# A change to a kernel

A Trainium2 kernel in raw Bass. Each change is traced through the code before it is run; then its result is given, and at the end why.

## The inputs

From the reference program:

~~~python
D_MODEL = 1024
BATCH = 1
SEQ = 512
DEPTH = 2
DEC_BATCH = 8
DEC_SEQ = 4
PAST_LEN = 2048
PAGE_SIZE = 128
HEAD_DIM = 64
N_HEADS_A = 6
D_A = N_HEADS_A * HEAD_DIM
D_B = 384
N_BLOCKS_B = 6
BLOCK_B = D_B // N_BLOCKS_B
N_HEADS_C = 4
DK_C = 64
DV_C = 64
D_C = N_HEADS_C * DV_C
D_MIX = D_A + D_B + D_C
DILATED_CONFIGS = ((128, 1), (512, 4), (2048, 16))
MAX_WINDOW = 2048
LOCAL_BLK = 128
CONV_W = 4
LRU_C = 8.0
MLSTM_CHUNK = 128
D_FF = 2816
D_PLE = 256
EPS = 1e-6
NEG = -1e30
SPLIT_SIZES = (D_A, D_A, D_A, D_B, D_B, D_C, D_C, D_C, D_C, N_HEADS_C, N_HEADS_C)
SPLIT_IDX = tuple(int(s) for s in np.cumsum(SPLIT_SIZES)[:-1])
N_IN = int(sum(SPLIT_SIZES))
kernel_name = "hybrid_dilated_rglru_mlstm_step"
~~~

The reference program's inputs, by name, type and shape:

~~~text
x_prompt: float32 [1, 512, 1024]
x_sample: float32 [8, 4, 1024]
cache_k: float32 [2, 8, 2048, 6, 64]
cache_v: float32 [2, 8, 2048, 6, 64]
state_conv: float32 [2, 8, 3, 384]
state_h: float32 [2, 8, 384]
state_C: float32 [2, 8, 4, 64, 64]
state_n: float32 [2, 8, 4, 64]
state_m: float32 [2, 8, 4]
p_prompt: float32 [2, 1, 512, 256]
p_sample: float32 [2, 8, 4, 256]
g_f1_pre: float32 [2, 1024]
w_f1_gate: float32 [2, 1024, 2816]
w_f1_up: float32 [2, 1024, 2816]
w_f1_down: float32 [2, 2816, 1024]
g_f1_post: float32 [2, 1024]
g_mix_pre: float32 [2, 1024]
w_in: float32 [2, 1024, 2952]
conv_w: float32 [2, 4, 384]
conv_b: float32 [2, 384]
w_rg_a: float32 [2, 6, 64, 64]
b_rg_a: float32 [2, 384]
w_rg_x: float32 [2, 6, 64, 64]
b_rg_x: float32 [2, 384]
lru_lambda: float32 [2, 384]
b_mlstm_i: float32 [2, 4]
b_mlstm_f: float32 [2, 4]
g_out_a: float32 [2, 384]
g_out_b: float32 [2, 384]
g_out_c: float32 [2, 256]
w_out: float32 [2, 1024, 1024]
g_mix_post: float32 [2, 1024]
g_f2_pre: float32 [2, 1024]
w_f2_gate: float32 [2, 1024, 2816]
w_f2_up: float32 [2, 1024, 2816]
w_f2_down: float32 [2, 2816, 1024]
g_f2_post: float32 [2, 1024]
g_ple_pre: float32 [2, 1024]
w_ple_gate: float32 [2, 1024, 1024]
w_ple_proj: float32 [2, 256, 1024]
g_ple_post: float32 [2, 1024]
~~~

## The kernel

This version passes the check below. Parts that the changes do not touch are left out, as marked.

~~~python
import numpy as np
from contextlib import ExitStack
import concourse.bass as bass
from concourse import mybir
F32 = mybir.dt.float32
F32R = mybir.dt.float32r
ALU = mybir.AluOpType
ACT = mybir.ActivationFunctionType
EXP_LN = "natural_log_exp_and_others"
P = 128
DEPTH, D, SEQ, NB, NT = 2, 1024, 512, 8, 4
TOK = SEQ + NB * NT
HALF = TOK // 2
DFF, HD, HA, HC, DB, DPLE = 2816, 64, 6, 4, 384, 256
KT = D // P
FT = DFF // P
# ... lines 17 to 30 left out
CH_IN = CH_D1 + C_DOWN
CH_OUT = CH_IN + C_IN
# ... lines 33 to 39 left out
X_F1, X_D1, X_IN, X_OB = CH_F1, CH_D1, CH_IN, CH_OUT
# ... lines 41 to 46 left out
A_BLOCKS = DB // P
B_BLOCKS = KT - A_BLOCKS
# ... lines 49 to 58 left out
RING = 4
# ... lines 60 to 69 left out
N_F1, N_MIX, N_OUT, N_F2, N_PLE = 0, 2 * KT, 4 * KT, 5 * KT, 7 * KT
# ... lines 71 to 85 left out
    def __init__(self, sem, per_layer, unit=1):
        self.sem, self.per, self.unit = sem, per_layer, unit
# ... lines 88 to 101 left out
def build(nc, I, O):
    x_in, weights, par, rgw, consts, pe_in = I["x"], I["weights"], I["par"], I["rgw"], I["consts"], I["pe"]
    ctx = ExitStack()
    with ctx:
        base = (nc.sbuf_base + 63) // 64 * 64
        here = [base]
        def place(name, shape, dt=F32, at=None):
            size = int(np.prod(shape[1:])) * 4
            offset = here[0] if at is None else at
            if at is None:
                here[0] += (size + 31) // 32 * 32
                assert here[0] <= nc.sbuf_usable_end, (name, here[0], nc.sbuf_usable_end)
            return nc.alloc_sbuf_tensor_at(name, shape, dt, offset=offset), offset, offset + (size + 31) // 32 * 32
        x, _, _ = place("x", [P, KT, 2, HALF])
        xh, a_xh, _ = place("xh", [P, KT, 2, HALF], F32R)
        xl, a_xl, e_xl = place("xl", [P, KT, 2, HALF], F32R)
        hh, a_h, _ = place("hh", [P, FT, 2, HALF], F32R)
        hl, _, e_h = place("hl", [P, FT, 2, HALF], F32R)
        raw, _, _ = place("raw", [P, 2, 8 * P])
        wh, a_wh, _ = place("wh", [P, RING, 8 * P], F32R)
        wl, a_wl, _ = place("wl", [P, RING, 8 * P], F32R)
        act_out, a_e, _ = place("act_out", [P, 2, 2, HALF])
        r1, a_r, _ = place("r1", [P, 2, HALF])
        r2, _, _ = place("r2", [P, 2, HALF])
        sq, a_sq, _ = place("sq", [P, 2, 2, HALF])
        acc, _, _ = place("acc", [P, 2, HALF])
        con, _, _ = place("con", [P, CON])
        pc2, _, _ = place("pc", [P, DEPTH, NPAR])
        dc2, _, _ = place("dc", [P, DEPTH, ND])
        sp, _, _ = place("sp", [P, DEPTH, 5, 4])
        stat, _, _ = place("stat", [P, 5, 4])
        rg, _, _ = place("rg", [P, 2, 3, P])
        y_ff, _, _ = place("y_ff", [P, KT, 2, HALF], at=a_xl)
        xl_y, _, _ = place("xl_y", [P, 3, 2, HALF], at=a_xl + 5 * TOK * 4)
        z, _, a = place("z", [P, NZ, TOK], at=a_h)
        z2 = z[:].rearrange("p k (h n) -> p k h n", h=2)
        zr, _, _ = place("z_split", [P, NZ, 2, HALF], F32R, at=a_h)
        a_kv = a
        kv, _, e = place("kv", [P, 2, 4, KV_HALF], at=a_kv)
        assert e <= e_h
        y_z, _, e = place("y_z", [P, KT, 2, HALF], at=a_h)
        sqx, _, e = place("sqx", [P, KT, 2, HALF], at=a_h + ZQ * TOK * 4)
        assert e <= e_h
# ... lines 145 to 150 stand in the diff
        bv, _, e = place("bv", [P, 3, TOK], at=e)
        xs, _, e = place("xs", [P, 3, NB, 7], at=e)
        h0, _, e = place("h0", [P, 3, NB], at=e)
        ht, _, e_b = place("ht", [P, 3, NB], at=e)
        vb = [place(f"vb_{i}", [32, 2, NB, HD], at=a)[0] for i, a in enumerate((a_e, a_sq))]
        lf, _, e = place("lf", [HC, TOK], at=a_e)
        br, _, e = place("br", [HC, TOK], at=e)
        gr_, _, e = place("gr_", [HC, TOK], at=a_r)
        gg, _, e = place("gg", [HC, TOK], at=a_sq)
        mt, _, e = place("mt", [HC, TOK], at=e)
        dw, _, e = place("dw", [HC, TOK], at=e)
        fb, _, e = place("fb", [HC, TOK], at=a_kv)
        wi, _, e = place("wi", [P, 2, TOK], at=e)
        em, _, e = place("em", [P, 2, TOK], at=e)
        wt, _, e = place("wt", [P, HC, P], at=e)
        at_, _, e = place("at", [P, HC, P], at=e)
        gc, _, e = place("gc", [P, 5, HC], at=e)
        hc, _, e = place("hc", [P, 2, TOK], at=e)
        kw, _, e = place("kw", [P, HC, HD], at=e)
        dn, _, e = place("dn", [P, 2, P], at=e)
        assert e <= a_kv + 16 * KV_HALF
        qw, _, e = place("qw", [P, 2, TOK], at=a_kv + 16 * KV_HALF)
        kc, _, e = place("kc", [P, 5, HC * HD], at=e)
        va, _, e = place("va", [P, 5, HC, HD + 1], at=e)
        assert e >= e_b
        cs, _, e = place("cs", [P, NB, 2, HD + 1], at=e)
        cp, _, e = place("cp", [P, 2, HD + 1], at=e)
        sel2, _, _ = place("sel2", [HC, 2 * P], at=e)
        kws, _, e = place("kws", [32, HC, HD], at=e)
        wsel, _, e = place("wsel", [32, HC], at=e)
        bm, _, e = place("bm", [32, NB], at=e)
        mp, _, e = place("mp", [HC, 8], at=e)
        m0, _, e = place("m0", [HC, NB], at=e)
        assert e <= a_kv + 32 * KV_HALF
        mo, _, e = place("mo", [HC, 1 + NB], at=a_kv + 32 * KV_HALF)
        sb_, _, e = place("sb", [P, NSB], at=e)
        assert e <= e_h, (e, e_h)
        vt, _, e = place("vt", [P, 4, 384], at=a_xh)
        vs, _, e = place("vs", [KEYS_NEW, 2, 384], at=e)
        pp, _, e = place("pp", [P, 4, SEQ], at=e)
        so, _, _ = place("so", [P, 384], at=e)
        sample_mask, _, e = place("sample_mask", [P, KS], at=e)
        qbd, _, e = place("qbd", [P, NB, 3, 32], at=e)
        pts, _, e = place("pts", [P, 8, P], at=e)
        assert e <= a_xl + 5 * TOK * 4, (e, a_xl)
        counts, _, _ = place("counts", [P, SEQ], at=a_xh)
        ptp = [place(f"ptp_{i}", [P, 2, 4, P], at=a)[0] for i, a in enumerate((a_e, a_sq))]
        ps_, _, _ = place("psm", [P, KS], at=a_r)
        ge, _, e = place("ge", [P, 3, TOK], at=a_sq)
        xh_sq, _, _ = place("xh_sq", [P, 3, 2, HALF], at=a_xh + 3 * TOK * 4)
        gr, _, _ = place("gr", [P, 2, HALF], at=a_kv)
        sample_counts, _, _ = place("sample_counts", [P, KS], at=a_r)
        psum = ctx.enter_context(nc.psum_tensor("psum", [P, 8, 512], F32))
        def T(i):
            return psum[:, 2 * i:2 * i + 2, 0:HALF]
        x_stat = psum[:, 2:6, HALF:HALF + HALF // 2]
        quarters = lambda v: v.rearrange("p (q n) -> p q n", q=4)
        b_stat = ((psum[:, 5, 0:HALF], slice(0, HALF)),
                  (psum[:, 6, HALF:HALF + HALF // 2], slice(HALF, HALF + HALF // 2)),
                  (psum[:, 7, HALF:HALF + HALF // 2], slice(HALF + HALF // 2, TOK)))
        Y_FF, Y_Z = ([v[:, k] for k in range(KT)] for v in (y_ff, y_z))
        Y_OUT = [xl_y[:, k] for k in range(3)] + [z2[:, k] for k in Y_TILES]
        def column(L, c):
            return pc2[:, L, c:c + 1]
        ident, ones, blk = con[:, K_ID:K_ID + P], con[:, K_ONE:K_ONE + P], con[:, K_BLK:K_BLK + P]
        prompt_mask = con[:, K_PADD:K_PADD + SEQ]
# ... lines 217 to 225 stand in the diff
        const_loaded = signal("const_loaded", 0, 16)
        x_loaded = [signal(f"x_loaded_{i}", 0, 16) for i in range(4)]
        counts_loaded = signal("prompt_counts_loaded", 0, 16)
        counts_ready = signal("prompt_counts_ready", 0)
        counts_log = signal("prompt_logs_ready", 0)
        par_loaded = signal("par_loaded", 0, 16)
        rg_loaded = signal("recurrent_weights_loaded", 1, 16)
        pe_loaded = signal("pe_loaded", 1, 16)
        mask_loaded = signal("masks_loaded", 2, 16)
        sb_loaded = signal("branch_state_loaded", 2, 16)
        sc_loaded = signal("memory_state_loaded", 1, 16)
        m0_loaded = signal("memory_max_loaded", 1, 16)
        kv_loaded = [[signal(f"kv_loaded_{h}_{j}", 4, 16) for j in range(4)] for h in range(2)]
        z_stored = signal("kv_rows_stored", 2, 16)
        sel_loaded = signal("pair_rows_loaded", 1, 16)
        sb_stored = signal("branch_state_stored", 1, 16)
        sc_stored = signal("memory_state_stored", 3, 16)
        x_stored = signal("x_stored", 0, 16)
        sq_ready = signal("y_square_ready", SQ_AT[4])
        sq_added = signal("y_square_added", ADD_AT[4])
        stat_done = signal("y_mean_square_done", 8)
        r1_ready = signal("post_rstd_ready", 8)
        yn_ready = signal("normed_y_ready", 8 * KT)
        xn_ready = signal("x_ready", 8 * KT)
# ... lines 250 to 255 left out
        nl_ready = signal("stage_input_lo_ready", 9 * KT)
# ... lines 257 to 320 left out
        pt_done = signal("probs_transposed", 24)
        pt_ready = signal("probs_token_major", 24)
        o_done = signal("attention_out_done", PAIRS)
        o_ready = signal("attention_out_ready", PAIRS)
        smx_ready = signal("sample_row_max_ready", 2)
        se_ready = signal("sample_exp_ready", 2)
        sp_done = signal("sample_probs_ready", 2)
        spt_done = signal("sample_probs_transposed", 4)
        spt_ready = signal("sample_probs_token_major", 4)
        so_copied = signal("sample_out_copied", 2)
        so_turned = signal("sample_out_turned", 2)
        so_ready = signal("sample_out_ready", 2)
        q_ready = signal("q_blocks_ready", 1)
        qz_ready = signal("q_blocks_zeroed", 1)
        kv_used = signal("kv_used", 8)
        fill_done = signal("early_half_done", KT)
        fill_ready = signal("early_half_ready", 2 * KT)
        part_done = signal("out_tile_done", KT // 2)
        gs_ready = signal("group_square_ready", 8)
        gst_done = signal("group_mean_done", 4)
        gr_ready = signal("group_rstd_ready", 4)
        block = ctx.enter_context(nc.Block())
        @block.sync
# ... lines 344 to 351 stand in the diff
                    if X_OB <= c < X_OA:
                        dst, src = raw[:, G % 2, 0:B_BLOCKS * P], weights[at, :, A_BLOCKS * P:]
                    elif X_OA <= c < X_F2:
# ... lines 355 to 370 stand in the diff
                    while next_chunk < L * X_ALL + c:
                        load(next_chunk)
# ... lines 373 to 378 stand in the diff
                    sy.wait_ge(used.sem, used.at(L, X_D1))
                    sy.dma_start(counts[:], consts[:, K_PMUL:K_PMUL + SEQ]).then_inc(counts_loaded.sem, 16)
                load_to(X_IN + 5)
                sy.wait_ge(used.sem, used.at(L, X_IN))
                sy.dma_start(xs[:, :, :, 0:3], I["sconv"][L]).then_inc(sb_loaded.sem, 16)
                sy.dma_start(h0[:], I["sh"][L]).then_inc(sb_loaded.sem, 16)
                sy.dma_start(m0[:], I["sm"][L]).then_inc(m0_loaded.sem, 16)
                sy.dma_start(sel2[:], consts[0:HC, K_SEL2:K_SEL2 + 2 * P]).then_inc(sel_loaded.sem, 16)
                sy.dma_start(cs[:], I["sc"][L]).then_inc(sc_loaded.sem, 16)
                load_to(X_IN + 22)
                sy.wait_ge(b_done.sem, b_done.at(L, 1))
                sy.dma_start(O["sb"][L], sb_[:, :]).then_inc(sb_stored.sem, 16)
                sy.wait_ge(z_ready.sem, z_ready.at(L, 18))
                sy.dma_start(O["v"][L], z[:, ZV:ZV + 3, :]).then_inc(z_stored.sem, 16)
                load_to(X_IN + 24)
                sy.wait_ge(z_ready.sem, z_ready.at(L, 21))
                sy.dma_start(O["k"][L], z[:, ZK:ZK + 3, :]).then_inc(z_stored.sem, 16)
                load_to(X_OB + 5)
                sy.wait_ge(used.sem, used.at(L, X_OB))
                sy.dma_start(sample_mask[:], consts[:, K_SADD:K_SADD + KS]).then_inc(mask_loaded.sem, 16)
                sy.wait_ge(z_ready.sem, z_ready.at(L, NZ))
                sy.dma_start(sample_counts[:], consts[:, K_SMUL:K_SMUL + KS]).then_inc(mask_loaded.sem, 16)
                for m in range(8):
# ... lines 402 to 417 left out
                    if m == 1 or m >= 4:
                        load_to(X_OB + (6 if m == 1 else m + 3))
                load_to(X_D2 + 5)
                sy.wait_ge(used.sem, used.at(L, X_D2))
                sy.dma_start(pe_raw[:], pe_in[L]).then_inc(pe_loaded.sem, 16)
                load_to(X_ALL + 2)
# ... lines 424 to 431 left out
        def _(pe):
            def block3(t, G, b, rh, rl, first, last):
                w_h, w_l = wh[:, G % RING, b * P:(b + 1) * P], wl[:, G % RING, b * P:(b + 1) * P]
# ... lines 435 to 438 left out
                return ins
            def tile(t, G, ahead_of={}):
                pe.wait_ge(lo.sem, G + 1)
                for k in range(KT):
                    if k in ahead_of:
                        ahead_of[k]()
                    ins = block3(t, G, k, xh[:, k], xl[:, k], k == 0, k == KT - 1)
                ins.then_inc(used.sem, 1)
            def half_block(t, G, b, rh, rl, h, first, last):
                w_h, w_l = wh[:, G % RING, b * P:(b + 1) * P], wl[:, G % RING, b * P:(b + 1) * P]
                for n, (w, r) in enumerate(((w_h, rh), (w_h, rl), (w_l, rh))):
                    ins = pe.matmul(T(t)[:, h, :], w, r[:, h, :], start=first and n == 0, stop=last and n == 2)
                return ins
            def y_mean_square(L, m, h):
                pe.wait_ge(sq_added.sem, sq_added.at(L, add_count(m, KT - 2, h)))
                pe.matmul(T(0)[:, h, :], ones, acc[:, h, :], start=True, stop=False)
                pe.wait_ge(sq_ready.sem, sq_ready.at(L, tile_count(m, KT - 1, h)))
                pe.matmul(T(0)[:, h, :], ones, sq[:, 1, h, :], start=False, stop=True).then_inc(stat_done.sem, 1)
            def x_mean_square(L, hq):
                if L == 0 and hq == 0:
                    pe.wait_ge(const_loaded.sem, 16)
                pe.wait_ge(sx_added.sem, sx_added.at(L, 3 * hq + 3))
                four = quarters(acc[:].rearrange("p h n -> p (h n)"))
# ... lines 462 to 469 stand in the diff
                        pe.wait_ge(nl_ready.sem, nl_ready.at(L, q + h * KT + k + 1))
                        for t in range(3):
                            if h == 0 and k == 0:
                                pe.wait_ge(lo.sem, G + t + 1)
                            ins = half_block(t, G + t, k, xh[:, k], xl[:, k], h, k == 0, k == KT - 1)
                            if h and k == KT - 1:
                                ins.then_inc(used.sem, 1)
                pe.wait_ge(lo.sem, G + 4)
                for k in range(KT):
                    if k == 6:
                        if copied is not None:
                            pe.wait_ge(t_copied.sem, t_copied.at(L, copied + 2))
                        x_mean_square(L, hq)
                    ins = block3(3, G + 3, k, xh[:, k], xl[:, k], k == 0, k == KT - 1)
                ins.then_inc(used.sem, 1)
            def gate_up(L, s):
                G = L * X_ALL + (X_F1, X_F2)[s]
                first_tiles(L, (N_F1, N_F2)[s], G, (0, 2)[s], copied=2 * s)
                n = s * FT
                for j in range(4):
                    if j == 0:
                        pe.wait_ge(t_copied.sem, t_copied.at(L, 2 * s + 1))
                    elif j == 1:
# ... lines 493 to 498 left out
                with pe.Fori(0, FT // 2 - 2) as f:
                    for j in range(4):
                        freed = gate_ready if j % 2 == 0 else h_ready
                        pe.wait_ge(freed.sem, freed.at(L, n + 2 + j // 2 + 1) + f * 2)
                        pe.wait_ge(lo.sem, (G + 8 + j + 1) + f * 4)
                        for k in range(KT):
                            ins = block3(j, G + j, k, xh[:, k], xl[:, k], k == 0, k == KT - 1)
                        ins.then_inc(used.sem, 1)
            def down(L, s):
                c = L * X_ALL + (X_D1, X_D2)[s]
                n = (s + 1) * FT
                for d in range(KT):
# ... lines 511 to 518 left out
                    for p in range(3):
                        pe.wait_ge(lo.sem, c + 1)
# ... lines 521 to 527 left out
                for h in range(2):
                    k = 0
                    for p in range(3):
                        if h == 0:
                            pe.wait_ge(lo.sem, c + p + 1)
                        for b in range(DOWN_BLOCKS[p]):
                            if h and k == 5:
                                y_mean_square(L, 2 * s, 0)
                            ins = half_block(3, c + p, b, hh[:, k], hl[:, k], h, k == 0, k == FT - 1)
# ... lines 537 to 553 left out
            def mix_tensor(pe, L):
                G = L * X_ALL + X_IN
                def turn_c(t):
                    r, cols = (slice(0, P), slice(t * P, (t + 1) * P)) if t < 4 else (slice(0, 32), slice(SEQ, TOK))
# ... lines 558 to 562 left out
                def turn_v(n):
# ... lines 564 to 568 left out
                    if n < 4:
                        r, cols = slice(0, P), slice(n * P, (n + 1) * P)
                    else:
                        at = SEQ + KEYS_NEW * (n - 4)
                        r, cols = slice(0, KEYS_NEW), slice(at, at + KEYS_NEW)
# ... lines 574 to 583 left out
                def group_mean_b():
                    for k in range(3):
# ... lines 586 to 588 left out
                        for dst, cols in b_stat:
                            ins = pe.matmul(dst, ones, z[:, ZXB + k, cols], start=(k == 0), stop=(k == 2))
# ... lines 591 to 625 left out
                def qk(t):
# ... lines 627 to 630 left out
                    for c in range(2):
                        for p in range(2):
                            r = slice(HD * p, HD * p + HD)
# ... lines 634 to 636 left out
                def read_piece(t, c, den):
                    n = P if t < 4 else 32
                    half = [slice(HD * p, HD * p + HD) for p in range(2)]
# ... lines 640 to 687 left out
                def sample_update(c):
# ... lines 689 to 692 left out
                    for p in range(2):
                        r, w = slice(HD * p, HD * p + HD), kws[:, 2 * c + p, :]
# ... lines 695 to 734 left out
                half_rows = [slice(HD * p, HD * p + HD) for p in range(2)]
                def fill(u, bank):
                    d, h = u // 2, u % 2
                    G = L * X_ALL + X_OB + d
                    if u == 0:
                        pe.wait_ge(nl_ready.sem, nl_ready.at(L, N_OUT + B_BLOCKS))
                    elif u <= FILL_END:
                        pe.wait_ge(fill_ready.sem, fill_ready.at(L, u))
                    if h == 0:
                        pe.wait_ge(lo.sem, G + 1)
                    for n, (k, l, m) in enumerate(EARLY):
                        w_h, w_l = (v[:, G % RING, n * P:(n + 1) * P] for v in (wh, wl))
# ... lines 747 to 822 left out
                def sample_values(g, half):
# ... lines 824 to 829 left out
                    for kb in range(7):
                        lo_, hi_ = max(kb * 384, half * KV_HALF), min((kb + 1) * 384, (half + 1) * KV_HALF)
                        if lo_ >= hi_:
                            continue
                        for j in range(4):
                            rr = slice(32 * j, 32 * j + 32)
# ... lines 836 to 838 left out
                    if half:
                        for j in range(4):
                            rr = slice(32 * j, 32 * j + 32)
# ... lines 842 to 887 left out
            def out_a(L):
# ... lines 889 to 892 left out
                for k in range(A_BLOCKS):
                    pe.wait_ge(nl_ready.sem, nl_ready.at(L, n + k + 1))
                    for t in range(3):
                        if k == 0:
                            pe.wait_ge(lo.sem, G + t // 2 + 1)
                            if t == 2:
                                pe.wait_ge(fill_ready.sem, fill_ready.at(L, 2 * KT))
                        ins = block3(t, G + t // 2, t % 2 * A_BLOCKS + k, xh[:, k], xl[:, k], k == 0, k == A_BLOCKS - 1)
                        if k == A_BLOCKS - 1:
                            done(ins, t)
                pe.wait_ge(lo.sem, G + 2)
                for k in range(A_BLOCKS):
                    ins = block3(3, G + 1, A_BLOCKS + k, xh[:, k], xl[:, k], k == 0, k == A_BLOCKS - 1)
                done(ins, 3)
                for h in range(2):
                    for d in range(4, KT):
                        if h == 0:
                            pe.wait_ge(lo.sem, G + d // 2 + 1)
                            pe.wait_ge(y_ready.sem, y_ready.at(L, tile_count(1, d - 4, 0)))
                        for k in range(A_BLOCKS):
                            ins = half_block(d % 4, G + d // 2, d % 2 * A_BLOCKS + k, xh[:, k], xl[:, k], h, k == 0,
# ... lines 914 to 921 left out
            for L in range(DEPTH):
# ... lines 923 to 938 left out
                for d in range(KT):
                    c = G + X_PJ + d // 4
                    pe.wait_ge(lo.sem, c + 1)
                    if d < 3:
                        pe.wait_ge(y_ready.sem, y_ready.at(L, tile_count(2, 5 + d, 1)))
                    else:
                        pe.wait_ge(pj_ready.sem, pj_ready.at(L, d - 2))
                    for k in range(2):
                        ins = block3(1 + d % 3, c, d % 4 * 2 + k, ph[:, k], pl[:, k], k == 0, k == 1)
                    ins.then_inc((used if d % 4 == 3 else pj_done).sem, 1)
                    if d == 1:
                        y_mean_square(L, 2, 1)
                pe.wait_ge(pj_ready.sem, pj_ready.at(L, KT))
                first_tiles(L, N_PLE, G + X_PG, 3)
                for d in range(4, KT):
                    pe.wait_ge(pg_ready.sem, pg_ready.at(L, d - 3))
                    if d < KT - 1:
                        tile(d % 4, G + X_PG + d)
                pe.wait_ge(lo.sem, G + X_PG + KT)
                for h in range(2):
                    for k in range(KT):
                        ins = half_block(3, G + X_PG + KT - 1, k, xh[:, k], xl[:, k], h, k == 0, k == KT - 1)
                    ins.then_inc((used if h else tail_done).sem, 1)
                y_mean_square(L, 3, 0)
                y_mean_square(L, 3, 1)
                steps.end()
        @block.scalar
        def _(act):
# ... lines 967 to 977 stand in the diff
                dst, src = (sq[:, k % 2], src) if h is None else (sq[:, k % 2, h], src[:, h])
                act.activation(dst, src, ACT.Square).then_inc(sq_ready.sem, 1)
            def post_rstd(L, m, h):
                act.wait_ge(stat_done.sem, stat_done.at(L, 2 * m + h + 1))
                steps.link(act.activation(r1[:, h], T(0)[:, h, :], ACT.Ln, bias=EPS, scale=1.0 / D))
                act.activation(r1[:, h], r1[:, h], ACT.Exp, scale=-0.5).then_inc(r1_ready.sem, 1)
            def pre_rstd(L, hq):
                four = quarters(r2[:].rearrange("p h n -> p (h n)"))
                act.wait_ge(xstat_done.sem, xstat_done.at(L, hq + 1))
                steps.link(act.activation(four, x_stat, ACT.Ln, bias=EPS, scale=1.0 / D))
                act.activation(r2[:], r2[:], ACT.Exp, scale=-0.5).then_inc(r2_ready.sem, 1)
# ... lines 989 to 999 stand in the diff
                    act.wait_ge(used.sem, G + t + 1)
                    act.copy(dst, T(t)).then_inc(t_copied.sem, 1)
                split(G + 4)
                split(G + 5)
                pre_rstd(L, (0, 2)[s])
                act.preload_act_table(ACT.Silu)
                for f in range(FT):
                    t = s * FT + f
                    act.wait_ge(gate_ready.sem, gate_ready.at(L, t + 1))
                    act.activation(act_out[:, f % 2], act_out[:, f % 2], ACT.Silu).then_inc(silu_ready.sem, 1)
                    split(G + 2 * f + 5 if f else G + 6)
                    act.wait_ge(h_ready.sem, h_ready.at(L, t + 1))
                    act.copy(hh[:, f], act_out[:, f % 2]).then_inc(hh_ready.sem, 1)
                    if 0 < f < FT - 1:
                        split(G + 2 * f + 6)
                act.preload_act_table_set(EXP_LN)
            def out_tiles(L, m, y, c):
                for d in range(KT - 1):
                    split(c + d * 3 + RING)
                    split(c + d * 3 + 1 + RING)
                    act.wait_ge(y_ready.sem, y_ready.at(L, tile_count(m, d, 0)))
                    square(L, m, d, y[d])
                    split(c + d * 3 + 2 + RING)
# ... lines 1023 to 1046 left out
            def group_rstd(L, n, dst, t, width):
                act.wait_ge(gst_done.sem, gst_done.at(L, n))
                steps.link(act.activation(dst, t, ACT.Ln, bias=EPS, scale=1.0 / width))
                act.activation(dst, dst, ACT.Exp, scale=-0.5).then_inc(gr_ready.sem, 1)
            def early_hi(L, n):
                act.wait_ge(n_ready.sem, n_ready.at(L, n + 1))
                act.copy(zr[:, EARLY[n][2]], z2[:, EARLY[n][1]]).then_inc(nh_ready.sem, 1)
# ... lines 1054 to 1078 left out
            def mix_scalar(L):
# ... lines 1080 to 1114 left out
                for t in range(5):
                    r = slice(0, P) if t < 4 else slice(0, 32)
                    act.wait_ge(tm_done.sem, tm_done.at(L, t + 1))
                    act.mul(kc[r, t, :], psum[r, 4 + t % 4, 0:256], SCALE)
                    act.copy(va[r, t, :, 0:HD],
# ... lines 1120 to 1122 left out
                for w, dst in enumerate((wi, em)):
                    for c in range(2):
                        act.wait_ge(wb_done.sem, wb_done.at(L, 2 * w + c + 1))
                        act.activation(dst[:, c, :].rearrange("p (h n) -> p h n", h=2), T(2 + c), ACT.Exp,
# ... lines 1127 to 1130 left out
                for t in range(4):
# ... lines 1132 to 1136 left out
                    if t == 2:
                        flat = acc[:].rearrange("p h n -> p (h n)")
                        act.wait_ge(gst_done.sem, gst_done.at(L, 1))
                        for src, cols in b_stat:
                            ins = act.activation(flat[:, cols], src, ACT.Ln, bias=EPS, scale=1.0 / DB)
# ... lines 1142 to 1151 left out
                def group_rstd_c(n, src, dst):
                    act.wait_ge(gst_done.sem, gst_done.at(L, n))
                    steps.link(act.activation(dst, src, ACT.Ln, bias=EPS, scale=1.0 / HD))
                    act.activation(dst, dst, ACT.Exp, scale=-0.5).then_inc(gr_ready.sem, 1)
# ... lines 1156 to 1160 left out
                def copy_v(n):
                    act.wait_ge(tm_done.sem, tm_done.at(L, 6 + n))
                    b = (2, 3, 5)[n % 3]
                    if n < 4:
                        act.copy(vt[:, n, :], psum[:, b, 0:384]).then_inc(tm_ready.sem, 1)
                    else:
                        act.copy(vs[:, n - 4, :], psum[0:KEYS_NEW, b, 0:384]).then_inc(tm_ready.sem, 1)
# ... lines 1168 to 1171 left out
                def copy_turned(g):
                    for q in range(2):
# ... lines 1174 to 1176 left out
                        src = psum[:, 2 + q, :].rearrange("p (k n) -> p k n", n=P)
                        if q == 0:
                            act.copy(pts[:, 0:4, :], src).then_inc(spt_ready.sem, 1)
                        else:
                            act.copy(pts[:, 4:7, :], src[:, 0:3, :])
                            act.copy(pts[0:KEYS_NEW, 7, :], src[0:KEYS_NEW, 3, :]).then_inc(spt_ready.sem, 1)
                for i in range(STEPS_A):
# ... lines 1184 to 1198 left out
                    if i >= FILL_STEP:
# ... lines 1200 to 1205 left out
                        act.copy(Y_OUT[d][:, h, :], psum[:, 7, 0:HALF]).then_inc(fill_ready.sem, 1)
# ... lines 1207 to 1210 left out
                    if 1 <= i < PAIRS + 1:
# ... lines 1212 to 1215 left out
                        for p in range(2):
                            u = 2 * j + p
                            act.wait_ge(pt_done.sem, pt_done.at(L, u + 1))
                            act.copy(ptp[j % 2][:, p, 0:n, :],
                                     psum[:, 4 + p, 0:n * P].rearrange("p (k n) -> p k n", n=P)) \
                               .then_inc(pt_ready.sem, 1)
                    if i == 1:
                        act.wait_ge(mk_ready.sem, mk_ready.at(L, 1))
                        act.activation(sample_counts[:], sample_counts[:], ACT.Ln).then_inc(ml_ready.sem, 1)
                    for g in range(2):
                        if i == S_MAX[g]:
                            act.wait_ge(smx_ready.sem, smx_ready.at(L, g + 1))
                            act.activation(ps_[:, :], ps_[:, :], ACT.Exp, scale=SCALE, bias=stat[:, 4, 1:2],
                                           accum_out=stat[:, 4, 2:3]).then_inc(se_ready.sem, 1)
                        if g and i == S_TURN[g]:
                            copy_turned(g)
                act.wait_ge(o_ready.sem, o_ready.at(L, PAIRS))
                act.wait_ge(so_ready.sem, so_ready.at(L, 2))
                act.wait_ge(sc_stored.sem, sc_stored.at(L, 3))
                for k in range(3):
                    act.activation(xh_sq[:, k], z2[:, ZV + k], ACT.Square).then_inc(gs_ready.sem, 1)
                split(G + KT + 1)
                group_rstd(L, 4, gr[:], T(0), DB)
                for k in range(A_BLOCKS):
                    act.wait_ge(n_ready.sem, n_ready.at(L, B_BLOCKS + k + 1))
                    act.copy(xh[:, k], act_out[:, k % 2]).then_inc(nh_ready.sem, 1)
                split(G + KT + 2)
                split(G + KT + 3)
# ... lines 1244 to 1259 stand in the diff
                if L == 0:
                    first_x()
                gate_up(L, 0)
                if L == 0:
                    act.wait_ge(counts_ready.sem, 1)
                    act.activation(counts[:], counts[:], ACT.Ln).then_inc(counts_log.sem, 1)
                c = G + X_D1
                out_tiles(L, 0, Y_FF, c)
                half_square(L, 0, KT - 1, Y_FF, 0)
                post_rstd(L, 0, 0)
                split(c + 21 + RING)
                enter(L, 1, L, 0, 0, [0])
                split(c + 22 + RING)
                enter(L, 1, L, 0, 0, range(1, 4))
                half_square(L, 0, KT - 1, Y_FF, 1)
                enter(L, 1, L, 0, 0, [4, 5])
                post_rstd(L, 0, 1)
                enter(L, 1, L, 0, 0, [6, 7])
                split(c + 23 + RING)
                enter(L, 1, L, 0, 1, range(KT))
                split(G + X_IN + 4)
                pre_rstd(L, 1)
                mix_scalar(L)
# ... lines 1283 to 1286 left out
                act.copy(ph[:], pe_raw[:]).then_inc(p_ready.sem, 1)
                c = G + X_D2
                out_tiles(L, 2, Y_FF, c)
                def embedding(d):
# ... lines 1291 to 1294 left out
                    act.copy(y_z[:, d], T(1 + d % 3)).then_inc(pj_ready.sem, 1)
# ... lines 1296 to 1327 left out
                        ple_square(d - 1)
                for h in range(2):
                    act.wait_ge(pg_ready.sem, pg_ready.at(L, KT + h))
                    act.activation(act_out[:, 1, h], act_out[:, 1, h], ACT.Sigmoid).then_inc(sg_ready.sem, 1)
                    if h:
                        act.preload_act_table_set(EXP_LN)
                    else:
                        ple_square(KT - 2)
                    act.wait_ge(ye_ready.sem, ye_ready.at(L, KT + h))
                    square(L, 3, KT - 1, y_z[:, KT - 1], h)
                post_rstd(L, 3, 0)
                if L + 1 < DEPTH:
                    enter(L + 1, 0, L, 3, 0, [0])
                post_rstd(L, 3, 1)
                if L + 1 < DEPTH:
                    enter(L + 1, 0, L, 3, 0, range(1, 4))
                    split(G + X_PG + KT - 1 + RING)
                    enter(L + 1, 0, L, 3, 0, range(4, KT))
                    enter(L + 1, 0, L, 3, 1, range(KT))
                steps.end()
        @block.vector
        def _(ve):
            def weight_lo(*chunks):
                for G in chunks:
# ... lines 1352 to 1358 stand in the diff
                part = lambda v: v if h is None else v[:, h]
                if i == 1:
                    a = sq[:, 0]
                else:
                    ve.wait_ge(sq_added.sem, sq_added.at(L, add_count(m, i - 1, h)))
                    a = part(acc[:])
                ve.tensor_tensor(part(acc[:]), a, part(sq[:, i % 2]), ALU.add).then_inc(sq_added.sem, 1)
            def join(L, m, y, g, h, ks, Ln=None, q=None, g_pre=None):
                def lo_part(k):
                    ve.wait_ge(nh_ready.sem, nh_ready.at(Ln, q + h * KT + k + 1))
                    ve.scalar_tensor_tensor(xl[:, k, h], x[:, k, h], column(Ln, g_pre + k), xh[:, k, h].bitcast(F32),
                                            ALU.mult, ALU.subtract).then_inc(nl_ready.sem, 1)
                n = (2 * m + h) * KT
                ve.wait_ge(r1_ready.sem, r1_ready.at(L, 2 * m + h + 1))
                def scaled(k):
                    ve.scalar_tensor_tensor(y[k][:, h], y[k][:, h], g[:, k:k + 1], r1[:, h], ALU.mult, ALU.mult) \
                      .then_inc(yn_ready.sem, 1)
                for k in ks:
                    if k == 0:
                        scaled(0)
                    if k < KT - 1:
                        scaled(k + 1)
                    ve.wait_ge(yn_ready.sem, yn_ready.at(L, n + k + 1))
                    ve.tensor_tensor(x[:, k, h], x[:, k, h], y[k][:, h], ALU.add).then_inc(xn_ready.sem, 1)
# ... lines 1383 to 1386 left out
            def x_squares(L, hq, *ahead):
                ve.wait_ge(sx_ready.sem, sx_ready.at(L, 2 * (hq + 1) * KT))
                n = 3 * hq
                for i, (dst, a, b) in enumerate(((sqx[:, 0:4], sqx[:, 0:4], sqx[:, 4:8]),
# ... lines 1391 to 1394 left out
                    ve.tensor_tensor(dst, a, b, ALU.add).then_inc(sx_added.sem, 1)
                weight_lo(*ahead)
                ve.wait_ge(r2_ready.sem, r2_ready.at(L, hq + 1))
            def gate_up(L, s):
                c = (X_F1, X_F2)[s]
# ... lines 1400 to 1516 left out
            def early_lo(L, n):
                _, l, m = EARLY[n]
                ve.wait_ge(nh_ready.sem, nh_ready.at(L, N_OUT + n + 1))
                ve.tensor_tensor(zr[:, l], z2[:, l], zr[:, m].bitcast(F32), ALU.subtract).then_inc(nl_ready.sem, 1)
# ... lines 1521 to 1525 left out
            def mix_vector(L):
# ... lines 1527 to 1606 left out
                for t in range(4):
                    c = slice(t * P, (t + 1) * P)
# ... lines 1609 to 1616 left out
                for t in range(4):
                    c = slice(t * P, (t + 1) * P)
                    e = slice((t + 1) * P - 1, (t + 1) * P)
# ... lines 1620 to 1627 left out
                for t in range(4):
                    c = slice(t * P, (t + 1) * P)
# ... lines 1630 to 1670 left out
                def denominator(t):
                    n = P if t < 4 else 32
                    c = slice(t * P, t * P + n)
# ... lines 1674 to 1677 left out
                def memory_out(t):
                    n = P if t < 4 else 32
                    c = slice(t * P, t * P + n)
# ... lines 1681 to 1683 left out
                def update(t):
# ... lines 1685 to 1687 left out
                    for p in range(2):
                        r = slice(HD * p, HD * p + HD)
# ... lines 1690 to 1716 left out
                product(0, slice(0, SEQ))
# ... lines 1718 to 1724 left out
                product(1, slice(SEQ, TOK))
# ... lines 1726 to 1754 left out
                for i in range(STEPS_A):
# ... lines 1756 to 1779 left out
                    if i == 1:
# ... lines 1781 to 1786 left out
                        for c in range(3):
                            for p in range(2):
                                r = slice(HD * p, HD * p + HD)
# ... lines 1790 to 1799 left out
                    for g in range(2):
                        if i == S_OUT[g]:
                            ve.wait_ge(so_turned.sem, so_turned.at(L, g + 1))
                            for c in range(3):
                                for p in range(2):
                                    r = slice(HD * p, HD * p + HD)
# ... lines 1806 to 1840 left out
                    ve.tensor_copy(Y_OUT[d][:, h, :], psum[:, 7 - (u - FILL_END), 0:HALF]).then_inc(fill_ready.sem, 1)
                def normed(k):
                    if k >= 2:
                        ve.wait_ge(nl_ready.sem, nl_ready.at(L, N_OUT + B_BLOCKS + k - 1))
                    ve.scalar_tensor_tensor(act_out[:, k % 2], z2[:, ZV + k], group_gain(L, k), gr[:],
                                            ALU.mult, ALU.mult).then_inc(n_ready.sem, 1)
                def lo_part(k):
                    ve.wait_ge(nh_ready.sem, nh_ready.at(L, N_OUT + B_BLOCKS + k + 1))
                    ve.tensor_tensor(xl[:, k], act_out[:, k % 2], xh[:, k].bitcast(F32), ALU.subtract) \
                      .then_inc(nl_ready.sem, 1)
                evac(FILL_END)
                weight_lo(L * X_ALL + X_OA + 1)
                ve.wait_ge(gr_ready.sem, gr_ready.at(L, 4))
                normed(0)
                normed(1)
                evac(FILL_END + 1)
                lo_part(0)
                normed(2)
                lo_part(1)
                evac(FILL_END + 2)
                lo_part(2)
                weight_lo(L * X_ALL + X_OA + 2, L * X_ALL + X_OA + 3)
            ve.memset(sp[:], 0.0).then_inc(prep_steps.sem, 1)
            ve.wait_ge(prep_steps.sem, 1)
# ... lines 1865 to 1873 stand in the diff
                weight_lo(2 + h)
            for L in range(DEPTH):
                steps = Steps(ve, dve_steps, L)
                G = L * X_ALL
                x_squares(L, 0, G + X_F1 + RING, G + X_F1 + RING + 1)
                gate_up(L, 0)
                if L == 0:
                    prepare()
                out_tiles(L, 0, Y_FF, G + X_D1)
                last_half(L, 0, Y_FF, G + X_D1, 0)
                g, to_mix = dc2[:, L, D_HALF1:D_HALF1 + 8], (L, N_MIX, G_MIXPRE)
                c = G + X_D1 + 3 * (KT - 1) + RING
                join(L, 0, Y_FF, g, 0, [0], *to_mix)
                weight_lo(c)
                join(L, 0, Y_FF, g, 0, [1], *to_mix)
                weight_lo(c + 1)
                join(L, 0, Y_FF, g, 0, [2, 3], *to_mix)
                last_half(L, 0, Y_FF, G + X_D1, 1)
                join(L, 0, Y_FF, g, 0, range(4, KT), *to_mix)
                weight_lo(c + 2)
                join(L, 0, Y_FF, g, 1, range(KT), *to_mix)
                x_squares(L, 1, G + X_IN + RING)
                mix_vector(L)
# ... lines 1897 to 1952 left out
                to_f1 = (L + 1, N_F1, G_F1PRE) if L + 1 < DEPTH else ()
# ... lines 1954 to 1960 left out
        def _(po):
            for L in range(DEPTH):
# ... lines 1963 to 1969 left out
                def value_blocks(c):
# ... lines 1971 to 1976 left out
                    for p in range(2):
                        src = va[0:32, 4, 2 * c + p:2 * c + p + 1, 0:HD].to_broadcast([32, NB, HD])
                        ins = from_block(vb[c][:, p], src, [[-NT, NB], [0, HD]])
# ... lines 1980 to 2039 left out
def lay_out(i):
# ... lines 2041 to 2049 left out
    for l in range(DEPTH):
# ... lines 2051 to 2061 left out
        part = [s[:, splits[n]:splits[n + 1]] for n in range(11)]
        q, k, v, xb, gb, qc, kc, vc, oc, ic, fc = part
# ... lines 2064 to 2071 left out
    out["weights"] = w.reshape(-1, P, 8 * P)
# ... lines 2073 to 2134 left out
~~~

## The check

Each version is built for the chip and then run in the instruction-level simulator with its race detector on. The run must end, and the outputs must be finite and agree with the reference within bounds. A version can fail by a data race, a semaphore race, a deadlock, NaN or inf, wrong values, a read of memory that it has not written, or a refusal by the build. The simulator fills memory that was never written with NaN and refuses most reads of bytes that still belong to an earlier tile.

## Change 1, to the kernel above

~~~diff
--- before.py
+++ after.py
@@ -145,6 +145,7 @@
         ph, _, _ = place("ph", [P, 2, 2, HALF], F32R, at=a_e)
         pl, _, _ = place("pl", [P, 2, 2, HALF], F32R, at=a_xh + 6 * TOK * 4)
         pe_raw, _, _ = place("pe_raw", [P, 2, 2, HALF], at=a_xh + 6 * TOK * 4)
+        raw_first, _, _ = place("raw_first", [P, 2, 8 * P], at=a_h)
         xc, _, e = place("xc", [P, 3, TOK], at=a_kv)
         gt, _, e = place("gt", [P, 3, 2, TOK], at=e)
         av, _, e = place("av", [P, 3, TOK], at=e)
@@ -217,9 +218,12 @@
         def width(G):
             c = G % X_ALL
             return (B_BLOCKS if X_OB <= c < X_OA else 2 * A_BLOCKS if X_OA <= c < X_F2 else KT) * P
+        def raw_of(G):
+            return raw_first[:, G % 2] if G in (2, 3) else raw[:, G % 2]
         def signal(name, per_layer, unit=1):
             return Signal(ctx.enter_context(nc.semaphore(name)), per_layer, unit)
         loaded = [signal(f"chunk_loaded_{s}", X_ALL // 2, 16) for s in range(2)]
+        first_loaded = [signal(f"first_chunk_loaded_{s}", 0, 16) for s in range(2)]
         hi = signal("chunk_hi_ready", X_ALL)
         lo = signal("chunk_lo_ready", X_ALL)
         used = signal("chunk_used", X_ALL)
@@ -344,8 +348,8 @@
         def _(sy):
             def load(G):
                 if G < DEPTH * X_ALL:
-                    if G >= 2:
-                        sy.wait_ge(lo.sem, G - 1)
+                    if G >= 4:
+                        sy.wait_ge(lo.sem, G - 1 if G >= 6 else G - 3)
                     layer, c = divmod(G, X_ALL)
                     at = layer * CHUNKS + (c if c < X_IN else CH_IN + Z_ORDER[c - X_IN] if c < X_OB else
                                            c if c < X_OA else CH_OUT + 2 * (c - X_OA) if c < X_F2 else c - C_OA)
@@ -355,16 +359,19 @@
                         dst = raw[:, G % 2, 0:2 * A_BLOCKS * P].rearrange("p (c n) -> p c n", c=2)
                         src = weights[at:at + 2, :, 0:A_BLOCKS * P].rearrange("c p n -> p c n")
                     else:
-                        dst, src = raw[:, G % 2, :], weights[at]
-                    sy.dma_start(dst, src).then_inc(loaded[G % 2].sem, 16)
+                        dst, src = raw_of(G), weights[at]
+                    sy.dma_start(dst, src).then_inc((first_loaded if G in (2, 3) else loaded)[G % 2].sem, 16)
             sy.dma_start(pc2[:], par.rearrange("l p n -> p l n")).then_inc(par_loaded.sem, 16)
-            for i in range(4):
-                sy.dma_start(x[:, 2 * i:2 * i + 2], x_in[:, 2 * i:2 * i + 2]).then_inc(x_loaded[i].sem, 16)
-                if i == 0:
-                    load(0)
-                    load(1)
+            load(0)
+            for h in range(2):
+                for i in range(2):
+                    part = (slice(None), slice(4 * i, 4 * i + 4), h)
+                    sy.dma_start(x[part], x_in[part]).then_inc(x_loaded[2 * h + i].sem, 16)
+                load(2 * h + 1)
+                if h == 0:
+                    load(2)
             sy.dma_start(con[:, 0:CON], consts[:, 0:CON]).then_inc(const_loaded.sem, 16)
-            next_chunk = 2
+            next_chunk = 4
             for L in range(DEPTH):
                 def load_to(c):
                     nonlocal next_chunk
@@ -373,6 +380,8 @@
                         next_chunk += 1
                 if L:
                     sy.wait_ge(rg_done.sem, rg_done.at(L - 1, 6))
+                else:
+                    load_to(X_F1 + 8)
                 sy.dma_start(rg[:], rgw[L]).then_inc(rg_loaded.sem, 16)
                 if L == 0:
                     load_to(X_D1 + 5)
@@ -462,8 +471,18 @@
                 for q in range(4):
                     ins = pe.matmul(x_stat[:, q, :], ones, four[:, q, :], start=True, stop=True)
                 ins.then_inc(xstat_done.sem, 1)
+            def opening_half():
+                for t in range(3):
+                    pe.wait_ge(lo.sem, t + 1)
+                    for k in range(KT):
+                        if t == 0:
+                            pe.wait_ge(nl_ready.sem, k + 1)
+                        half_block(t, t, k, xh[:, k], xl[:, k], 0, k == 0, k == KT - 1)
             def first_tiles(L, q, G, hq, m=None, copied=None):
                 for h in range(2):
+                    if h == 0 and L == 0 and q == N_F1:
+                        opening_half()
+                        continue
                     for k in range(KT):
                         if h == 0 and k == 3 and m is not None:
                             y_mean_square(L, m, 1)
@@ -967,11 +986,14 @@
             def split(G):
                 if G >= DEPTH * X_ALL:
                     return
-                act.wait_ge(loaded[G % 2].sem, 16 * (G // 2 + 1))
+                if G in (2, 3):
+                    act.wait_ge(first_loaded[G % 2].sem, 16)
+                else:
+                    act.wait_ge(loaded[G % 2].sem, 16 * (G // 2 + (G < 2)))
                 if G >= RING:
                     act.wait_ge(used.sem, G - RING + 1)
                 n = width(G)
-                act.copy(wh[:, G % RING, 0:n], raw[:, G % 2, 0:n]).then_inc(hi.sem, 1)
+                act.copy(wh[:, G % RING, 0:n], raw_of(G)[:, 0:n]).then_inc(hi.sem, 1)
             def square(L, m, k, src, h=None):
                 if k >= 2:
                     act.wait_ge(sq_added.sem, sq_added.at(L, add_count(m, max(k - 2, 1), h)))
@@ -989,11 +1011,13 @@
             def x_hi(L, hq, k, h):
                 g = column(L, (G_F1PRE, G_MIXPRE, G_F2PRE, G_PLEPRE)[hq] + k)
                 act.activation(xh[:, k, h], x[:, k, h], ACT.Copy, scale=g).then_inc(nh_ready.sem, 1)
+            def x_square(k, h):
                 act.activation(sqx[:, k, h], x[:, k, h], ACT.Square).then_inc(sx_ready.sem, 1)
             def enter(L, hq, Lm, m, h, ks):
                 for k in ks:
                     act.wait_ge(xn_ready.sem, xn_ready.at(Lm, (2 * m + h) * KT + k + 1))
                     x_hi(L, hq, k, h)
+                    x_square(k, h)
             def gate_up(L, s):
                 G = L * X_ALL + (X_F1, X_F2)[s]
                 for t, dst in enumerate((act_out[:, 0], r1[:])):
@@ -1244,16 +1268,20 @@
             def first_x():
                 for h in range(2):
                     for k in range(KT):
-                        if h == 0:
-                            act.wait_ge(x_loaded[k // 2].sem, 16)
+                        if k % 4 == 0:
+                            act.wait_ge(x_loaded[2 * h + k // 4].sem, 16)
                         x_hi(0, 0, k, h)
+                        if h == 0 and k == 5:
+                            split(1)
                     split(2 + h)
+                for h in range(2):
+                    for k in range(KT):
+                        x_square(k, h)
             act.preload_act_table_set(EXP_LN)
             act.wait_ge(par_loaded.sem, 16)
-            split(0)
-            split(1)
             act.wait_ge(lam_ready.sem, 1)
             act.activation(sp[:, :, 1, :], sp[:, :, 0, :], ACT.Exp, scale=-1.0).then_inc(lam_exp.sem, 1)
+            split(0)
             for L in range(DEPTH):
                 steps = Steps(act, act_steps, L)
                 G = L * X_ALL
@@ -1352,7 +1380,7 @@
                     if G < DEPTH * X_ALL:
                         n = width(G)
                         ve.wait_ge(hi.sem, G + 1)
-                        ve.tensor_tensor(wl[:, G % RING, 0:n], raw[:, G % 2, 0:n], wh[:, G % RING, 0:n].bitcast(F32),
+                        ve.tensor_tensor(wl[:, G % RING, 0:n], raw_of(G)[:, 0:n], wh[:, G % RING, 0:n].bitcast(F32),
                                          ALU.subtract).then_inc(lo.sem, 1)
             def add_square(L, m, i, h=None):
                 ve.wait_ge(sq_ready.sem, sq_ready.at(L, tile_count(m, i, h)))
@@ -1865,9 +1893,11 @@
             lam = pc2[:, :, LAM:LAM + 3]
             ve.wait_ge(par_loaded.sem, 16)
             ve.scalar_tensor_tensor(sp[:, :, 0, 0:3], lam, -1.0, lam, ALU.mult, ALU.max).then_inc(lam_ready.sem, 1)
-            weight_lo(0, 1)
+            weight_lo(0)
             for h in range(2):
                 for k in range(KT):
+                    if h == 0 and k == 6:
+                        weight_lo(1)
                     ve.wait_ge(nh_ready.sem, h * KT + k + 1)
                     ve.scalar_tensor_tensor(xl[:, k, h], x[:, k, h], column(0, G_F1PRE + k), xh[:, k, h].bitcast(F32),
                                             ALU.mult, ALU.subtract).then_inc(nl_ready.sem, 1)
~~~

### Trace

1. The hunks in order.
   - Placement: `raw_first` [P,2,1024] F32 at `a_h`, 8192 bytes per partition.
   - `raw_of(G)` and two semaphores `first_loaded`.
   - `load`: chunks 2 and 3 have no wait, 4 and 5 wait for `lo` G-3, later ones for G-1. Destination and semaphore differ for 2 and 3.
   - Opening DMAs: `x` goes by halves h and by four k; chunks 0 to 3 are interleaved; `next_chunk = 4`.
   - Layer 0 runs `load_to(X_F1 + 8)` before `rg`.
   - PE: `opening_half` replaces h=0 of the first `first_tiles`.
   - ACT: the counts in `split`; `x_square` is taken out of `x_hi`; `first_x` is reordered; `split(0)` comes after `lam_exp`.
   - DVE: `weight_lo` reads `raw_of`; `weight_lo(1)` moves to k=6.

2. Load counts. Do the `loaded` thresholds still fit the skipped chunks? `loaded[0]` receives chunks 0, 4, 6: totals 16, 32, 48. `16 * (G // 2 + (G < 2))` gives 16, 32, 48. `loaded[1]` receives 1, 5, 7: 16, 32, 48, and the formula gives 16, 32, 48. A late even chunk, G=100, is DMA number 50 on its semaphore after two skips and one shift: G//2 = 50, threshold 800, correct. Chunks 2 and 3 have one DMA each on `first_loaded`, threshold 16. The Trainium skill's DMA page warns against two DMAs in flight on one semaphore. Load 4 waits for `lo` 1, which follows ACT's wait on chunk 0's full 16; load 6 waits for `lo` 5, after chunk 4 landed. Only one is outstanding per semaphore.

3. Reuse of `raw`. Load 4 overwrites slot 0, whose last readers are `split(0)` and `weight_lo(0)`. `lo` 1 is the increment of `weight_lo(0)`, which waited for `hi` 1. Load 5 needs `lo` 2, giving the same for chunk 1. Load 6 needs `lo` 5 and load 7 needs `lo` 6: chunks 4 and 5 read. Were load 6 allowed at G-3 it would race, but `G - 1 if G >= 6` excludes that.

4. Operands. Chunks 2 and 3 are below `X_OB`, so they take the `else` branch; width is KT*P = 1024 and `raw_first[:, G % 2]` has 1024 elements. `G in (2, 3)` is the global number, so layer 1 never matches. `x[part]` with `h` an integer is [P,4,272] for both sides if `x_in` has `x`'s four dimensions; the former `x_in[:, 2*i:2*i+2]` was copied into [P,2,2,272], which agrees. Four DMAs cover k 0..7 and h 0..1 completely.

5. Does `raw_first` collide with `hh`? 8192/2176 is 3.76, so it covers `hh[:, 0]` to part of `hh[:, 3]`. First writer there is `act.copy(hh[:, f], ...)` at f=0. ACT's own reads, `split(2)` and `split(3)`, precede it. DVE's last read is `weight_lo(3)`, giving `lo` 4. PE waits `lo.sem, G + 4` before tile 3, within which `xstat_done` is raised; ACT waits for `xstat_done` in `pre_rstd(L, 0)` before any `hh` copy. `hl` starts 22 tiles later. This is ordered through real waits.

6. Does it collide with `sqx`, at `a_h + ZQ * TOK * 4`? The squares are now after `split(3)` on ACT, but no printed wait puts them after DVE's `weight_lo(3)`. Overlap requires ZQ below 4, and the definition of ZQ is left out. Other printed lines constrain it. `enter(L + 1, 0, L, 3, 0, ...)` writes `sqx[:, k, 0]` while `y_z[:, k+1..7, 0]` is still to be added to `x`. With ZQ from 1 to 7, `sqx[k]` lies on `y_z[k+ZQ]` and would destroy it in the passing kernel. ZQ=0 would put `sqx[k]` exactly on `y_z[k]`. In the PLE stage `y_z[:, d]` is filled by `act.copy(y_z[:, d], T(1 + d % 3))` and all eight are waited for (`pj_ready.at(L, KT)`) before `first_tiles`, while the entering squares for the same stage must survive to `x_mean_square`, and `y_z` must last until the final join. PE issues projection d=1 before `y_mean_square(L, 2, 1)`, so the h=1 squares come late. Two live sets on the same bytes would be hard to reconcile with that. The evidence points to ZQ of at least 8, which starts `sqx` at 17408 bytes or more, beyond 8192. This closes by inference, not by a printed constant.

7. ACT and DVE opening, by hand. ACT: `lam_exp`, `split(0)` (hi 1), `x_hi` k=0..5 (nh 1..6), `split(1)` (hi 2), k=6,7 (nh 8), `split(2)` (hi 3), h=1 (nh 16), `split(3)` (hi 4), then 16 squares (sx 16). DVE: `lam_ready`, `weight_lo(0)` on hi 1, k=0..5 on nh 1..6, `weight_lo(1)` on hi 2, k=6,7, `weight_lo(2)` on hi 3, h=1 on nh 9..16, `weight_lo(3)` on hi 4. Every wait meets an increment that ACT reaches without needing DVE, apart from `lam_ready`, issued first. No cycle.

8. First reads of `x`. ACT waits `x_loaded[2 * h + k // 4]` at k=0 and 4 for each h: indices 0,1,2,3, matching the DMA's `2 * h + i`. DVE reads `x` after the corresponding `nh_ready`, so it inherits the landing. `pc2` was waited for by both engines. The delayed squares read `x` before any join writes it, since DVE's first `x_squares` waits for all 16 `sx_ready`.

9. PE. `opening_half`: t=0 waits `lo` 1 and `nl_ready` 1..8; t=1 waits `lo` 2, t=2 `lo` 3. DVE raises `lo` 2 between nl 6 and 7, and `lo` 3 after nl 8: all reachable. Then `continue`, and h=1 waits nl 9..16; its omitted `lo` waits were done in `opening_half`. `used` is raised once for each t at h=1, k=7: 1, 2, 3. Does the skipped h=0 body lose something? `y_mean_square` there needs `m`, which is None for this call.

10. PSUM. `T(t)[:, h]` lies in bank 2t+h, so t=0..2, h=0 opens banks 0, 2, 4 one after another and h=1 opens 1, 3, 5. Each group begins with `start` at k=0, n=0 and none shares a bank with another open one. `x_mean_square` uses banks 2 to 5 after those groups end, while tile 3 is in banks 6 and 7.

11. Onward progress. ACT's `gate_up` waits `used` 1, 2 and copies; `split(4)` needs `used` 1 and load 4 (needs `lo` 1); `split(5)` needs `used` 2 and load 5 (`lo` 2). DVE sums the squares first, then `weight_lo(4)` on hi 5 and 5 on hi 6. PE's `x_mean_square` needs those sums and two `t_copied`; neither needs chunk 4. Sync blocks in `load_to(8)`: load 6 on `lo` 5, load 7 on `lo` 6, both met without `rg`. `con` was issued before, and `rg`'s use is in the mixing stage.

12. `x_hi` without the square: could another caller starve `sx_ready`? `enter` now calls `x_square` after it, in the old order, and `first_x` supplies its 16. Possible callers in omitted lines cannot be checked. Two more semaphores are added; the full list of signals is not printed.

13. Weighing. No certain fault was found. The riskiest new access is DVE's read of `raw_first` at `a_h`; against `hh` it closes by PE's `lo` G+4 wait followed by `pre_rstd`'s `xstat_done`, and against `sqx` by the inferred ZQ. Should that inference fail, a data race would be met first. The forecast is a pass.

Verdict before the run: it passes the check (chance of passing: 87 in 100).

### Result

The version passed the check. It also gave the right result on a Trainium2 chip.

## Why change 1 passed

A near version failed with a semaphore race:

~~~text
SemaphoreRace: Activation (I-14033) waits for semaphore $100 chunk_loaded_0 >= 16, which can be met by SP (I-135) (incremented it to 16) and also by SP (I-139) (incremented it to 32): on hardware the wait may pass after either.
~~~

From that version to this one:

~~~diff
--- before.py
+++ after.py
@@ -224,4 +224,5 @@
             return Signal(ctx.enter_context(nc.semaphore(name)), per_layer, unit)
         loaded = [signal(f"chunk_loaded_{s}", X_ALL // 2, 16) for s in range(2)]
+        first_loaded = [signal(f"first_chunk_loaded_{s}", 0, 16) for s in range(2)]
         hi = signal("chunk_hi_ready", X_ALL)
         lo = signal("chunk_lo_ready", X_ALL)
@@ -360,5 +361,5 @@
                     else:
                         dst, src = raw_of(G), weights[at]
-                    sy.dma_start(dst, src).then_inc(loaded[G % 2].sem, 16)
+                    sy.dma_start(dst, src).then_inc((first_loaded if G in (2, 3) else loaded)[G % 2].sem, 16)
             sy.dma_start(pc2[:], par.rearrange("l p n -> p l n")).then_inc(par_loaded.sem, 16)
             load(0)
@@ -986,5 +987,8 @@
                 if G >= DEPTH * X_ALL:
                     return
-                act.wait_ge(loaded[G % 2].sem, 16 * (G // 2 + 1))
+                if G in (2, 3):
+                    act.wait_ge(first_loaded[G % 2].sem, 16)
+                else:
+                    act.wait_ge(loaded[G % 2].sem, 16 * (G // 2 + (G < 2)))
                 if G >= RING:
                     act.wait_ge(used.sem, G - RING + 1)
~~~

The easiest place to break it is the opening, where `load` lets chunks 2 and 3 go with no wait (`if G >= 4`). Chunks 0 and 2 are then both in flight, as are 1 and 3.

The near version sent both of a pair to `loaded[G % 2]`. Its message says the Activation wait for `chunk_loaded_0 >= 16` can be met by SP I-135 or by SP I-139. These are likely `load(0)` and `load(2)`, and the wait likely `split(0)`. The message gives the checker's rule. The Trainium skill's DMA page gives the chip's reason: engine completions of a second DMA can fill the count of the first. The near version on a chip: not run.

Here `first_loaded if G in (2, 3) else loaded` gives chunks 2 and 3 their own semaphores. `16 * (G // 2 + (G < 2))` recounts the rest: chunks 0, 4, 6 wait for 16, 32, 48. Chunk 4 is issued only after `lo` 1, which needs chunk 0's full 16. The old kernel was protected by `if G >= 2: sy.wait_ge(lo.sem, G - 1)`, which held chunk 2 back until `lo` 1.

The aliased `raw_first` is safe from `hh` because PE waits for `lo` G+4 before `xstat_done`, and `pre_rstd` waits for that.

The trace in hindsight. Step 2 decided it: separate `first_loaded` semaphores, thresholds 16, 32, 48, and one outstanding DMA on each semaphore. One phrase there is false: "after two skips and one shift". Only chunk 2 is missing from the even semaphore, so chunk 100 is number 51 - 1 = 50; the threshold 800 stands. Step 6 rested on ZQ, whose definition is left out. The pass agrees with its inference that `sqx` lies clear of `raw_first`, without showing the value. Step 12 left omitted callers of `x_hi` and the full semaphore list open; the build and the run found no fault in either. The counts 8192/2176 = 3.76 and `nh_ready` 16 recompute correctly.

To carry over. When a change lets a second DMA start before the first one's completion has been waited for, check that no wait on a semaphore which both increment counts the first alone; if the second is moved to its own semaphore, recount every later threshold on the old semaphore for the transfers moved away.
